# A change to a kernel

A Trainium2 kernel in Tile. Each change is traced through the code before it is run; then its result is given, and at the end why.

## The inputs

From the reference program:

~~~python
D_MODEL = 1024
BATCH = 1
SEQ = 2048
DEPTH = 2
CHUNK = 64
TM_HEAD = 64
TM_WIDTH = D_MODEL // 2
TM_HEADS = TM_WIDTH // TM_HEAD
TM_DECAY_RANK = 64
TM_AICL_RANK = 64
TM_LN_EPS = 64e-5
SC_WIDTH = D_MODEL // 2
SC_KERNEL = 3
CF_WIDTH = D_MODEL // 2
CF_KERNEL = 31
SSD_HEAD = 64
SSD_WIDTH = D_MODEL // 2
SSD_HEADS = SSD_WIDTH // SSD_HEAD
SSD_STATE = 128
SSD_GROUPS = 2
SSD_HPG = SSD_HEADS // SSD_GROUPS
SSD_CONV = 4
SSD_XBC = SSD_WIDTH + 2 * SSD_GROUPS * SSD_STATE
TM_COLS = 4 * TM_WIDTH + TM_DECAY_RANK + TM_AICL_RANK
SC_COLS = 4 * SC_WIDTH
EVEN_COLS = TM_COLS + SC_COLS
CF_COLS = 3 * CF_WIDTH
SSD_COLS = SSD_WIDTH + SSD_XBC + SSD_HEADS
ODD_COLS = CF_COLS + SSD_COLS
NORM_EPS = 1e-6
kernel_name = "hybrid_rwkv7_shortconv_conformer_ssd_trunk"
_first_inputs = setup_inputs
_narrow_inputs = setup_inputs
~~~

The reference program's inputs, by name, type and shape:

~~~text
x: float32 [1, 2048, 1024]
c: float32 [1, 1024]
ada_w: float32 [2, 1024, 3072]
ada_b: float32 [2, 3072]
norm_pre: float32 [2, 1024]
norm_post: float32 [2, 1024]
ev_w_in: float32 [1, 1024, 4224]
ev_w_out: float32 [1, 1024, 1024]
tm_mu: float32 [1, 2176]
tm_w0: float32 [1, 512]
tm_w2: float32 [1, 64, 512]
tm_a0: float32 [1, 512]
tm_a2: float32 [1, 64, 512]
tm_k_k: float32 [1, 8, 64]
tm_k_a: float32 [1, 8, 64]
tm_r_k: float32 [1, 8, 64]
tm_lnx_g: float32 [1, 512]
tm_lnx_b: float32 [1, 512]
sc_conv_w: float32 [1, 3, 512]
od_w_in: float32 [1, 1024, 3080]
od_w_out: float32 [1, 1024, 1024]
cf_conv_w: float32 [1, 31, 512]
cf_conv_b: float32 [1, 512]
cf_ln_g: float32 [1, 512]
cf_ln_b: float32 [1, 512]
ssd_conv_w: float32 [1, 4, 1024]
ssd_conv_b: float32 [1, 1024]
ssd_dt_bias: float32 [1, 8]
ssd_a_log: float32 [1, 8]
ssd_d: float32 [1, 8]
ssd_norm_g: float32 [1, 512]
~~~

## The kernel

This version passes the check below. Parts that the changes do not touch are left out, as marked.

~~~python
from contextlib import ExitStack
import numpy as np
import concourse.bass as bass
import concourse.tile as tile
from concourse import mybir
from concourse._compat import with_exitstack
F32 = mybir.dt.float32
F32R = mybir.dt.float32r
BF16 = mybir.dt.bfloat16
AF = mybir.ActivationFunctionType
ALU = mybir.AluOpType
AX = mybir.AxisListType
PSUM = bass.MemoryType.PSUM
DRAM = bass.MemoryType.DRAM
P = 128
D = 1024
KT = D // P
HALF = 1024
BL = 512
CH = 64
# ... lines 21 to 27 stand in the diff
_OFF = {}
_n = 0
for _name, _w in _COLS:
    _OFF[_name] = (_n, _n + _w)
    _n += _w
NCOL = _n
_CONST = [("ident", 128), ("maskbd", 128), ("onesbd", 128), ("tri", 128), ("parity", 2), ("xinit", 512)]
# ... lines 35 to 40 left out
def host_constants():
    c = np.zeros((P, NCONST + 512), np.float32)
    i = np.arange(P)
    c[:, slice(*_COFF["ident"])] = np.eye(P)
    s, t = i[:, None] % CH, np.arange(CH)[None, :]
    c[:, slice(*_COFF["maskbd"])] = np.concatenate([s < t, s <= t], 1)
    c[:, slice(*_COFF["onesbd"])] = i[:, None] // CH == i[None, :] // CH
    c[:, slice(*_COFF["tri"])] = i[:, None] <= i[None, :]
    dup = (i % 32) // 16
    c[:, slice(*_COFF["parity"])] = dup[:, None] == np.arange(2)[None, :]
    x = np.zeros((P, 16, 32), np.float32)
    for j in range(16):
        x[i, j, 2 * j + dup] = 1.0
    c[:, slice(*_COFF["xinit"])] = x.reshape(P, 512)
    return c
class Job:
    def __init__(self, load, evac, pre=None, mm=None):
        self.load, self.evac, self.pre, self.mm = load, evac, pre, mm
class Trunk:
# ... lines 60 to 89 stand in the diff
    def cst(self, name):
        lo, hi = _COFF[name]
        return self.cc[:, lo:hi]
    def setup(self):
        nc, I = self.nc, self.I
        self.cp = self.const.tile([P, NCOL], F32, name="cp")
        nc.sync.dma_start(out=self.cp, in_=I["cols"])
# ... lines 97 to 103 stand in the diff
            n[0] += w
            return d[:, n[0] - w:n[0]]
        V = nc.vector
        self.omu = take(17)
        V.tensor_scalar(out=self.omu, in0=self.col("mu"), scalar1=-1.0, scalar2=1.0, op0=ALU.mult, op1=ALU.add)
        self.hw0, self.ha0 = take(4), take(4)
        V.tensor_scalar(out=self.hw0, in0=self.col("w0"), scalar1=0.5, scalar2=None, op0=ALU.mult)
        V.tensor_scalar(out=self.ha0, in0=self.col("a0"), scalar1=0.5, scalar2=None, op0=ALU.mult)
        self.hka, self.omhka = take(4), take(4)
        V.tensor_scalar(out=self.hka, in0=self.col("k_a"), scalar1=0.5, scalar2=None, op0=ALU.mult)
        V.tensor_scalar(out=self.omhka, in0=self.col("k_a"), scalar1=-0.5, scalar2=1.0, op0=ALU.mult, op1=ALU.add)
        self.nkk = take(4)
        V.tensor_scalar(out=self.nkk, in0=self.col("k_k"), scalar1=-1.0, scalar2=None, op0=ALU.mult)
        self.lnxg8 = take(4)
        V.tensor_scalar(out=self.lnxg8, in0=self.col("lnx_g"), scalar1=8.0, scalar2=None, op0=ALU.mult)
        self.hsdb = take(8)
        V.tensor_scalar(out=self.hsdb, in0=self.col("sd_b"), scalar1=0.5, scalar2=None, op0=ALU.mult)
        self.hcfg, self.hcflb = take(4), take(4)
        V.tensor_scalar(out=self.hcfg, in0=self.col("cf_g"), scalar1=0.5, scalar2=None, op0=ALU.mult)
        V.tensor_scalar(out=self.hcflb, in0=self.col("cf_lb"), scalar1=0.5, scalar2=None, op0=ALU.mult)
        self.carry = self.const.tile([P, 17 + 8], F32, name="carry")
        V.memset(self.carry, 0.0)
        self.ones = self.const.tile([P, P], F32, name="ones")
# ... lines 127 to 163 stand in the diff
        for hb in range(2):
            ps = self.tr.tile([P, BL], F32, name="tr")
# ... lines 166 to 174 stand in the diff
        self.nc.scalar.copy(out=hi, in_=raw)
        (eng or self.nc.gpsimd).tensor_tensor(out=lo, in0=raw, in1=hi.bitcast(F32), op=ALU.subtract)
    def load_w(self, src, eng=None):
        r = self.raw(src)
        w = []
        for z in range(2):
            t = self.wp.tile([P, 2, BL], F32R, name="w")
            self.split(t[:, 0], t[:, 1], r[:, z * BL:(z + 1) * BL], eng)
            w.append(t)
        return lambda i, k: w[k // 4][:, i, (k % 4) * P:(k % 4 + 1) * P]
    def proj(self, ps, w, a):
        n = 0
        for k in range(KT):
            for i, j in ((0, 0), (0, 1), (1, 0)):
                self.nc.tensor.matmul(ps, lhsT=w(i, k), rhs=a[:, j, k * BL:(k + 1) * BL],
                                      start=(k == 0 and i + j == 0), stop=(k == KT - 1 and i == 1))
# ... lines 191 to 292 stand in the diff
        p = self.st
        self.SC = p.tile([P, 16, 2, P], F32, name="SC")
        self.AR = p.tile([P, 16, P], F32, name="AR")
        self.BKT = p.tile([P, 16, 2, CH], F32, name="BKT")
        self.UV = p.tile([P, 16, 2, CH], F32, name="UV")
        self.scal = p.tile([P, 16, 2], F32, name="scal")
# ... lines 299 to 309 left out
    def mixed(self, ps, ti, tag, bufs=1):
        nc = self.nc
        q = self.t.tile([P, BL + 1], F32, name="q", bufs=2)
        nc.scalar.activation(out=q[:, 1:BL + 1], in_=ps, func=AF.Copy, scale=self.col("mu", ti, ti + 1))
        nc.gpsimd.tensor_copy(q[:, 0:1], self.carry[:, ti:ti + 1])
        nc.gpsimd.tensor_copy(self.carry[:, ti:ti + 1], q[:, BL:BL + 1])
# ... lines 316 to 322 stand in the diff
        def evac_wda(bl, ps):
            self.wda[bl] = self.mixed(ps, 16, "wda", 2)
            A.activation(out=self.wda[bl][0:64], in_=self.wda[bl][0:64], func=AF.Tanh)
        jobs = [Job(W(16), evac_wda)]
# ... lines 327 to 333 stand in the diff
        t = self.t
        mult, add = ALU.mult, ALU.add
        R = (slice(0, 64), slice(64, 128))
        mask = self.cst("maskbd")
        pc = slice(p, p + 1)
        c3 = lambda ap: ap.rearrange("p (c t) -> p c t", t=CH)
        Pt, PI, E, kf, BK, bv, sg = ([None, None] for _ in range(7))
        cs = [slice(0, 8), slice(8, 16)]
        w2 = [None]
        def decay(bl):
            if bl == 0:
                w2[0] = t.tile([P, P], F32, name="w2a2")
                nc.sync.dma_start(out=w2[0], in_=self.I["w2a2"][:, p * P:(p + 1) * P])
            ps = self.tr.tile([P, BL], F32, name="tr")
            TE.matmul(ps, lhsT=w2[0][R[0]], rhs=self.wda[bl][R[0]], start=True, stop=True)
            lw = t.tile([P, BL], F32, name="tA")
            A.activation(out=lw, in_=ps, func=AF.Tanh, scale=0.5, bias=self.hw0[:, pc])
            V.tensor_scalar(out=lw, in0=lw, scalar1=-DECAY, scalar2=-DECAY, op0=mult, op1=add)
            V.tensor_tensor_scan(out=lw, data0=self.reset, data1=lw, initial=0.0, op0=mult, op1=add)
            ps = self.tr.tile([P, BL], F32, name="tr")
            TE.matmul(ps, lhsT=w2[0][R[1]], rhs=self.wda[bl][R[1]], start=True, stop=True)
            th = t.tile([P, BL], F32, name="tD", bufs=2)
            A.activation(out=th, in_=ps, func=AF.Tanh, scale=0.5, bias=self.ha0[:, pc])
            pt = t.tile([P, 8, CH + 1], F32, name="tP", bufs=2)
# ... lines 358 to 360 left out
            A.activation(out=pi, in_=lw, func=AF.Exp, scale=-1.0)
# ... lines 362 to 365 left out
        def evac_k(bl, ps):
            while self.chain_done < (bl + 1) * 8:
                self.tick()
# ... lines 369 to 373 left out
            bk = BK[bl] = t.tile([P, 8, P], F32, name="BK", bufs=2)
# ... lines 375 to 379 left out
            self.bg.append(norm(bl, kap))
        def norm(bl, kap):
            ps = self.tr.tile([P, 4, 2, CH], F32, name="tr")
            for q in range(4):
                TE.transpose(out=ps[:, q].rearrange("p r n -> p (r n)"), in_=kap[:, q * P:(q + 1) * P], identity=self.ident)
            yield
            sq = t.tile([P, 4, 2, CH], F32, name="tA")
            A.activation(out=sq, in_=ps, func=AF.Square)
            ss = self.small.tile([P, 4, 2], F32, name="kss")
            V.tensor_reduce(out=ss, in_=sq, axis=AX.X, op=add)
            V.tensor_scalar(out=ss, in0=ss, scalar1=1e-24, scalar2=None, op0=ALU.max)
            V.reciprocal(out=ss, in_=ss)
            for r in range(2):
                for par in range(2):
                    V.tensor_scalar(out=self.scal[R[1 - r], bl * 8 + par:bl * 8 + 8:2, r], in0=ss[R[par], :, r],
                                    scalar1=-0.5, scalar2=None, op0=mult)
            yield
        def evac_r(bl, ps):
            rm = self.mixed(ps, p, "tG", 2)
            V.tensor_tensor(out=self.AR[:, cs[bl], CH:P], in0=c3(rm), in1=Pt[bl][:, :, 1:CH + 1], op=mult)
            V.scalar_tensor_tensor(out=kf[bl], in0=rm, scalar=self.col("r_k", p, p + 1), in1=kf[bl], op0=mult, op1=mult)
            self.bg.append(scores(bl))
        def scores(bl):
            for c4 in range(2):
                pss = []
                for r in range(2):
                    ps = self.tr.tile([P, 4, P], F32, name="tr")
                    pss.append(ps)
                for c in range(4):
                    for r in range(2):
                        TE.matmul(pss[r][:, c], lhsT=BK[bl][R[r], c4 * 4 + c], rhs=self.AR[R[r], bl * 8 + c4 * 4 + c], start=True, stop=True)
# ... lines 411 to 417 left out
            pss = []
            for r in range(2):
                ps = self.tr.tile([P, 8, CH], F32, name="tr")
# ... lines 421 to 436 left out
            ps = self.tr.tile([P, BL], F32, name="tr")
# ... lines 438 to 441 left out
            ps = self.tr.tile([P, 4, 2, CH], F32, name="tr")
# ... lines 443 to 451 left out
            th = t.tile([P, BL], F32, name="tA")
# ... lines 453 to 457 left out
        for bl in range(2):
# ... lines 459 to 463 left out
    def inverse(self):
        nc = self.nc
        V, A, TE = nc.vector, nc.scalar, nc.tensor
# ... lines 467 to 469 left out
        mult, add = ALU.mult, ALU.add
        TT = t.tile([P, 32, 32], F32, name="BK", bufs=2)
        quad = [(1 - q // 2, q % 2, slice(q * 32, q * 32 + 32)) for q in range(4)]
        for hd, blk, rows in quad:
            src = SC[rows, :, hd, blk * 32:blk * 32 + 32].rearrange("p c t -> p t c").unsqueeze(2).broadcast_to([32, 32, 2, 16])
# ... lines 475 to 489 left out
        XF = t.tile([P, 32, 16, 2], F32, name="BK", bufs=2)
        V.tensor_tensor(out=XF, in0=X.rearrange("p j t -> p t j").unsqueeze(3).broadcast_to([P, 32, 16, 2]),
                        in1=self.cst("parity").unsqueeze(1).unsqueeze(1).broadcast_to([P, 32, 16, 2]), op=mult)
        XT = t.tile([P, 32, 2, 16], F32, name="BK", bufs=2)
        V.transpose(out=XT, in_=XF)
# ... lines 495 to 500 left out
        ps = self.tr.tile([P, 16, 32], F32, name="tr")
# ... lines 502 to 507 left out
        ps = self.tr.tile([P, 16, 32], F32, name="tr")
# ... lines 509 to 514 left out
    def wkv_chunk(self, p, c, yp):
        nc = self.nc
        V, A, G, TE = nc.vector, nc.scalar, nc.gpsimd, nc.tensor
        SC, AR, UV, BKT = self.SC, self.AR, self.UV, self.BKT
# ... lines 519 to 523 left out
        zp = self.ch.tile([P, CH], F32, name="ch")
# ... lines 525 to 530 left out
        up = self.ch.tile([P, CH], F32, name="ch")
# ... lines 532 to 537 left out
        sps = self.ch.tile([P, CH], F32, name="ch")
# ... lines 539 to 541 left out
        V.scalar_tensor_tensor(out=sn, in0=sps, scalar=PL, in1=sp, op0=ALU.mult, op1=ALU.add)
# ... lines 543 to 549 left out
    def wkv_out(self, h, p, bl, yp, bv, sg):
        nc = self.nc
        V, A, G, TE = nc.vector, nc.scalar, nc.gpsimd, nc.tensor
        add, mult = ALU.add, ALU.mult
# ... lines 554 to 556 left out
        m = self.small.tile([P, 8], F32, name="ym")
        V.tensor_reduce(out=m, in_=y, axis=AX.X, op=add)
        V.tensor_scalar(out=m, in0=m, scalar1=1.0 / CH, scalar2=None, op0=mult)
        V.tensor_tensor(out=y, in0=y, in1=m.unsqueeze(2).broadcast_to([P, 8, CH]), op=ALU.subtract)
        yield
        sq = self.t.tile([P, 8, CH], F32, name="tA")
        A.activation(out=sq, in_=y, func=AF.Square)
        v = self.small.tile([P, 8], F32, name="yv")
        V.tensor_reduce(out=v, in_=sq, axis=AX.X, op=add)
# ... lines 566 to 569 left out
        V.tensor_tensor(out=y, in0=y, in1=v.unsqueeze(2).broadcast_to([P, 8, CH]), op=mult)
        yield
        ps = self.tr.tile([P, BL], F32, name="tr")
        for q in range(4):
            TE.transpose(out=ps[:, q * P:(q + 1) * P], in_=y[:, 2 * q:2 * q + 2].rearrange("p a n -> p (a n)"), identity=self.ident)
        yield
        o = self.t.tile([P, BL], F32, name="yo", bufs=2)
        A.activation(out=o, in_=ps, func=AF.Identity, scale=self.lnxg8[:, p:p + 1], bias=self.col("lnx_b", p, p + 1))
        V.tensor_tensor(out=o, in0=o, in1=bv[bl], op=add)
        V.scalar_tensor_tensor(out=o, in0=o, scalar=0.5, in1=sg[bl], op0=mult, op1=mult)
# ... lines 580 to 583 left out
    def shortconv_jobs(self, h, g, W):
        nc = self.nc
        V, A, G = nc.vector, nc.scalar, nc.gpsimd
        add, mult = ALU.add, ALU.mult
        t = self.t
        hs, us = [None, None], [None, None]
        w = self.col("sc_w")
# ... lines 591 to 605 left out
        def evac_g(bl, ps):
            th = t.tile([P, BL], F32, name="tA")
            A.activation(out=th, in_=ps, func=AF.Tanh, scale=0.5)
# ... lines 609 to 612 left out
    def odd_setup(self):
        nc = self.nc
        V = nc.vector
        p = self.st
        mult = ALU.mult
        self.cfw = p.tile([P, 124], F32, name="cfw")
        V.tensor_scalar(out=self.cfw, in0=self.col("cf_w"), scalar1=0.5, scalar2=None, op0=mult)
        self.sdw = p.tile([P, 40], F32, name="sdw")
        V.tensor_scalar(out=self.sdw, in0=self.cp[:, _OFF["sd_w"][0]:_OFF["sd_b"][1]], scalar1=0.5, scalar2=None, op0=mult)
        self.na = p.tile([P, 8], F32, name="na")
        nc.scalar.activation(out=self.na, in_=self.col("a_log"), func=AF.Exp)
        V.tensor_scalar(out=self.na, in0=self.na, scalar1=-1.0, scalar2=None, op0=mult)
        self.ccf = p.tile([P, 4, 30], F32, name="ccf")
        V.memset(self.ccf, 0.0)
        self.csd = p.tile([P, 8, 3], F32, name="csd")
        V.memset(self.csd, 0.0)
# ... lines 629 to 635 stand in the diff
        jobs = [Job(self.load_dt, lambda bl, ps: self.evac_dt(b, st, ps), mm=self.mm_dt)]
        for g in range(2):
            jobs.append(Job(W(20 + g), lambda bl, ps, g=g: self.evac_xbc(4 + g, st, ps)))
        for g in range(2):
            jobs.append(Job(W(22 + g), lambda bl, ps, g=g: self.evac_xbc(6 + g, st, ps)))
        for j in range(4):
            jobs.append(Job(W(16 + j), lambda bl, ps, j=j: self.evac_xbc(j, st, ps)))
        for j in range(4):
            jobs.append(Job(W(12 + j), lambda bl, ps, j=j: self.evac_gate(st["sz"], j, ps, "sz")))
        cf = []
        for j in range(4):
            cf.append(Job(W(4 + j), lambda bl, ps, j=j: self.evac_glu(st, j, ps)))
            cf.append(Job(W(j), lambda bl, ps, j=j: self.evac_val(st, j, ps)))
        cg = [Job(W(8 + j), lambda bl, ps, j=j: self.evac_gate(st["cg"], j, ps, "cg")) for j in range(4)]
        def last(bl, ps, f=jobs[-1].evac):
            f(bl, ps)
            for q in range(4):
                self.bg.append(self.ssd_chunk(b, q, st))
        jobs[-1].evac = last
        def last(bl, ps, f=cg[-1].evac):
            f(bl, ps)
            self.bg.append(self.conf_out(b, st))
        cg[-1].evac = last
        return jobs + cf + cg
    def evac_gate(self, out, j, ps, tag):
        out[j] = th = self.t.tile([P, BL], F32, name=tag, bufs=4)
        self.nc.scalar.activation(out=th, in_=ps, func=AF.Tanh, scale=0.5)
        self.nc.vector.scalar_tensor_tensor(out=th, in0=th, scalar=1.0, in1=ps, op0=ALU.add, op1=ALU.mult)
    def evac_glu(self, st, g, ps):
        st["th"] = self.t.tile([P, BL], F32, name="tA")
        self.nc.scalar.activation(out=st["th"], in_=ps, func=AF.Tanh, scale=0.5)
    def evac_val(self, st, g, ps):
        nc = self.nc
        V, G = nc.vector, nc.gpsimd
        u = self.t.tile([P, BL + 30], F32, name="u", bufs=2)
        G.tensor_copy(u[:, 0:30], self.ccf[:, g])
        V.scalar_tensor_tensor(out=u[:, 30:BL + 30], in0=st["th"], scalar=1.0, in1=ps, op0=ALU.add, op1=ALU.mult)
        G.tensor_copy(self.ccf[:, g], u[:, BL:BL + 30])
        self.bg.append(self.conv31(st, g, u))
    def conv31(self, st, g, u):
        nc = self.nc
        V, A, G = nc.vector, nc.scalar, nc.gpsimd
        add, mult = ALU.add, ALU.mult
        w = lambda j: self.cfw[:, 4 * j + g:4 * j + g + 1]
        acc = st["co"][g] = self.t.tile([P, BL], F32, name="co", bufs=4)
        side = self.t.tile([P, BL], F32, name="cs")
        A.activation(out=acc, in_=u[:, 0:BL], func=AF.Identity, scale=w(0), bias=self.col("cf_b", g, g + 1))
        A.mul(out=side, in_=u[:, 1:BL + 1], mul=w(1))
        pool = list(range(2, 2 + POOL_TAPS))
        dve = list(range(2 + POOL_TAPS, 31))
        while dve:
# ... lines 687 to 689 left out
            if pool:
                j = pool.pop(0)
                pr = self.t.tile([P, BL], F32, name="pr", bufs=2)
                A.mul(out=pr, in_=u[:, j:j + BL], mul=w(j))
                G.tensor_tensor(out=side, in0=pr, in1=side, op=add)
            yield
        assert not pool
        V.tensor_tensor(out=acc, in0=acc, in1=side, op=add)
        yield
    def conf_out(self, b, st):
        nc = self.nc
        V, A, G, TE = nc.vector, nc.scalar, nc.gpsimd, nc.tensor
        add, mult = ALU.add, ALU.mult
# ... lines 703 to 705 left out
        for q in range(4):
            ps = self.tr.tile([P, BL], F32, name="tr")
            for g in range(4):
                TE.transpose(out=ps[:, g * P:(g + 1) * P], in_=co[g][:, q * P:(q + 1) * P], identity=self.ident)
            yield
            sts = self.small.tile([P, 6], F32, name="bst")
# ... lines 712 to 722 left out
            ps = self.tr.tile([P, BL], F32, name="tr")
# ... lines 724 to 726 left out
            w = t.tile([P, BL], F32, name="yo", bufs=2)
# ... lines 728 to 738 left out
        V, A, G = nc.vector, nc.scalar, nc.gpsimd
        add, mult = ALU.add, ALU.mult
# ... lines 741 to 752 left out
        V.scalar_tensor_tensor(out=acc, in0=th, scalar=1.0, in1=acc, op0=add, op1=mult)
# ... lines 754 to 760 left out
        ps = self.tr.tile([P, 4, P], F32, name="tr")
# ... lines 762 to 782 left out
    def evac_dt(self, b, st, ps):
        raw = self.t.tile([16, BL], F32, name="tA")
        self.nc.scalar.copy(out=raw, in_=ps[0:16])
        self.bg.insert(0, self.ssd_dt(b, st, raw))
    def ssd_dt(self, b, st, raw):
        nc = self.nc
        V, A, G, TE = nc.vector, nc.scalar, nc.gpsimd, nc.tensor
        add, mult = ALU.add, ALU.mult
        t = self.t
        ps = self.tr.tile([P, 4, 16], F32, name="tr")
# ... lines 793 to 799 left out
        V.tensor_tensor(out=z, in0=r[:, :, 0:8], in1=r[:, :, 8:16], op=add)
        V.tensor_tensor(out=z, in0=z, in1=self.col("dt_b").unsqueeze(1).broadcast_to([P, 4, 8]), op=add)
        V.scalar_tensor_tensor(out=u, in0=z, scalar=-1.0, in1=z, op0=mult, op1=ALU.max)
        A.activation(out=u, in_=u, func=AF.Exp, scale=-1.0)
        yield
        V.tensor_scalar(out=s, in0=u, scalar1=2.0, scalar2=None, op0=add)
        V.reciprocal(out=s, in_=s)
        V.tensor_tensor(out=u, in0=u, in1=s, op=mult)
        V.tensor_tensor(out=s, in0=u, in1=u, op=mult)
        V.tensor_scalar(out=h, in0=s, scalar1=1.0 / 17, scalar2=None, op0=mult)
# ... lines 810 to 812 left out
        V.scalar_tensor_tensor(out=h, in0=h, scalar=1.0, in1=u, op0=add, op1=mult)
        V.tensor_scalar(out=z, in0=z, scalar1=0.0, scalar2=None, op0=ALU.max)
        V.scalar_tensor_tensor(out=dt, in0=h, scalar=2.0, in1=z, op0=mult, op1=add)
        V.tensor_tensor(out=da, in0=dt, in1=self.na.unsqueeze(1).broadcast_to([P, 4, 8]), op=mult)
        yield
        ps = self.tr.tile([P, 4, 8], F32, name="tr")
        TE.matmul(ps, lhsT=self.cst("tri"), rhs=da, start=True, stop=True)
# ... lines 820 to 822 left out
        ps = self.tr.tile([32, P], F32, name="tr")
        TE.transpose(out=ps, in_=acs.rearrange("p c h -> p (c h)"), identity=self.ident)
        at = t.tile([32, P], F32, name="at")
# ... lines 826 to 832 left out
    def ssd_chunk(self, b, q, st):
        nc = self.nc
        V, A, G, TE = nc.vector, nc.scalar, nc.gpsimd, nc.tensor
        add, mult, sub = ALU.add, ALU.mult, ALU.subtract
        t = self.t
        dt, acs, el, ad, B, C, sz = (st[n] for n in ("dt", "acs", "el", "ad", "B", "C", "sz"))
        ts = slice(q * P, (q + 1) * P)
        hb = lambda ap, n=CH: ap.unsqueeze(2).broadcast_to([P, 8, n])
# ... lines 841 to 843 left out
        nc.sync.dma_start(out=rep, in_=ad[q * 8:(q + 1) * 8].unsqueeze(0).broadcast_to([P, 8, P]))
        ps = self.tr.tile([P, 4, P], F32, name="tr")
        for g in range(2):
            TE.matmul(ps[:, g], lhsT=B[g][:, ts], rhs=C[g][:, ts], start=True, stop=True)
            TE.transpose(out=ps[:, 2 + g], in_=B[g][:, ts], identity=self.ident)
        yield
        cb = t.tile([P, 2, P], F32, name="cb")
        V.tensor_tensor(out=cb, in0=ps[:, 0:2], in1=self.cst("tri").unsqueeze(1).broadcast_to([P, 2, P]), op=mult)
        BT = t.tile([P, 2, P], F32, name="BT")
        A.copy(out=BT, in_=ps[:, 2:4])
        cd = self.small.tile([P, 8], F32, name="cd")
        A.activation(out=cd, in_=rep[:, :, P - 1], func=AF.Exp)
        de = self.small.tile([P, 8], F32, name="de")
        V.tensor_tensor(out=de, in0=rep[:, :, P - 1], in1=acs[:, q], op=sub)
        A.activation(out=de, in_=de, func=AF.Exp)
        xd = t.tile([P, BL], F32, name="xd")
        V.tensor_tensor(out=h3(xd), in0=x, in1=hb(dt[:, q]), op=mult)
        yield
        xw = t.tile([P, BL], F32, name="xw")
        V.tensor_tensor(out=h3(xw), in0=h3(xd), in1=hb(de), op=mult)
# ... lines 864 to 868 left out
        for g in range(2):
            V.tensor_tensor(out=rep[:, 4 * g:4 * g + 4], in0=rep[:, 4 * g:4 * g + 4],
                            in1=cb[:, g:g + 1].broadcast_to([P, 4, P]), op=mult)
        yield
        sps = self.ch.tile([P, BL], F32, name="ch")
        for g in range(2):
            TE.matmul(sps[:, g * 256:(g + 1) * 256], lhsT=BT[:, g], rhs=xw[:, g * 256:(g + 1) * 256], start=True, stop=True)
        yo = self.yps.tile([P, BL], F32, name="yp")
        for g in range(2):
            TE.matmul(yo[:, g * 256:(g + 1) * 256], lhsT=C[g][:, ts], rhs=self.S[:, g * 256:(g + 1) * 256], start=True, stop=True)
# ... lines 879 to 883 left out
        V.tensor_tensor(out=h3(sn), in0=h3(self.S), in1=hb(cd), op=mult)
        V.tensor_tensor(out=sn, in0=sn, in1=sps, op=add)
        self.S = sn
        y = t.tile([P, BL], F32, name="sy")
        V.tensor_tensor(out=h3(y), in0=h3(yo), in1=hb(el[:, q]), op=mult)
        yield
        V.tensor_tensor(out=h3(xw), in0=x, in1=hb(self.col("sd_d")), op=mult)
        V.tensor_tensor(out=y, in0=y, in1=xw, op=add)
        V.tensor_tensor(out=y, in0=y, in1=yd, op=add)
        ps = self.tr.tile([P, BL], F32, name="tr")
        for j in range(4):
            TE.transpose(out=ps[:, j * P:(j + 1) * P], in_=sz[j][:, ts], identity=self.ident)
        yield
        V.tensor_tensor(out=y, in0=y, in1=ps, op=mult)
        sq = t.tile([P, BL], F32, name="th", bufs=2)
        ss = self.small.tile([P, 1], F32, name="ss")
        A.activation(out=sq, in_=y, func=AF.Square, accum_out=ss)
        self.rstd(ss, SSDW, 4e-6)
        yield
        yield
        V.tensor_scalar(out=y, in0=y, scalar1=ss, scalar2=None, op0=mult)
        yield
        ps = self.tr.tile([P, 4, P], F32, name="tr")
        for j in range(4):
            TE.transpose(out=ps[:, j], in_=y[:, j * P:(j + 1) * P], identity=self.ident)
        yield
        o = t.tile([P, 4, P], F32, name="yo", bufs=2)
        V.tensor_tensor(out=o, in0=ps, in1=self.col("sd_ng").unsqueeze(2).broadcast_to([P, 4, P]), op=mult)
        nc.sync.dma_start(out=self.y[1][b][:, 4:8, ts], in_=o)
        yield
SSDW = 512
POOL_TAPS = 9
def tile_trunk(ctx, tc, I, out, T):
# ... lines 917 to 964 stand in the diff
        "sd_b": col(a["ssd_conv_b"]), "sd_ng": col(a["ssd_norm_g"]), "dt_b": rep(a["ssd_dt_bias"]), "a_log": rep(a["ssd_a_log"]),
        "sd_d": rep(a["ssd_d"]),
    }
    f["cols"] = np.concatenate([parts[n] for n, _ in _COLS], 1)
    f["consts"] = host_constants()
    return {n: np.ascontiguousarray(v, dtype=np.float32) if v.dtype == np.float32 else v for n, v in f.items()}
def kernel(**inputs):
    import concourse.bacc as bacc
    from concourse.bass_utils import run_bass_kernel_spmd
    T = inputs["x"].shape[1]
    nc = bacc.Bacc("TRN2", target_bir_lowering=False, num_devices=1)
    arrays, I = {}, {}
    for n, v in lay_out(inputs).items():
        arrays[f"in_{n}_dram"] = v
        I[n] = nc.dram_tensor(f"in_{n}_dram", v.shape, mybir.dt.from_np(v.dtype), kind="ExternalInput").ap()
    out = nc.dram_tensor("out_0_dram", (T, D), F32, kind="ExternalOutput").ap()
    with tile.TileContext(nc) as tc, ExitStack() as ctx:
        tile_trunk(ctx, tc, I, out, T)
    r = run_bass_kernel_spmd(nc, [arrays], core_ids=[0])
    return r.results[0]["out_0_dram"].reshape(1, T, D)
~~~

## The check

Each version is built for the chip and then run in the instruction-level simulator with its race detector on. The run must end, and the outputs must be finite and agree with the reference within bounds. A version can fail by a data race, a semaphore race, a deadlock, NaN or inf, wrong values, a read of memory that it has not written, or a refusal by the build. The simulator fills memory that was never written with NaN and refuses most reads of bytes that still belong to an earlier tile. Tile gives a tile its slot at its first write; tiles of one tag take their slots in the order in which the code first writes them, while other ready work may be reordered; a deadlock over slots is found when the kernel is built.

## Change 1, to the kernel above

~~~diff
--- before.py
+++ after.py
@@ -21,7 +21,7 @@
 TM_TILES = 17
 DECAY = 0.5 * float(np.exp(-0.5))
 _COLS = [
-    ("ada_b", 48), ("norm_pre", 16), ("norm_post", 16), ("mu", 17), ("w0", 4), ("a0", 4), ("k_k", 4),
+    ("c", 8), ("ada_b", 48), ("norm_pre", 16), ("norm_post", 16), ("mu", 17), ("w0", 4), ("a0", 4), ("k_k", 4),
     ("k_a", 4), ("r_k", 4), ("lnx_g", 4), ("lnx_b", 4), ("sc_w", 12), ("cf_w", 124), ("cf_b", 4),
     ("cf_g", 4), ("cf_lb", 4), ("sd_w", 32), ("sd_b", 8), ("sd_ng", 4), ("dt_b", 8), ("a_log", 8), ("sd_d", 8),
 ]
@@ -60,30 +60,42 @@
     def __init__(self, ctx, tc, I, out, T, dbg=None):
         self.ctx, self.tc, self.nc, self.I, self.out, self.T = ctx, tc, tc.nc, I, out, T
         self.NH = T // HALF
-        self.bg = []
+        self.bg, self.urgent, self.slow = [], [], []
+        self.held = False
+        self.h, self.wo = {}, {}
         nc = self.nc
         pool = lambda n, b, **k: ctx.enter_context(tc.tile_pool(name=n, bufs=b, **k))
         self.const = pool("const", 1)
         self.act = pool("act", 2)
         self.wp = pool("wp", 4)
-        self.xp = pool("xp", 4)
+        self.xp = pool("xp", 2)
         self.small = pool("small", 3)
         self.pp = pool("pp", 3, space=PSUM)
         self.tr = pool("tr", 2, space=PSUM)
         self.ch = pool("ch", 1, space=PSUM)
         self.yps = pool("yps", 2, space=PSUM)
         self.dram = pool("dram", 1, space=DRAM)
-    def tick(self, n=1):
-        for _ in range(n):
-            if not self.bg:
-                return
+    def step(self, queue):
+        held = False
+        if queue:
             try:
-                next(self.bg[0])
+                held = next(queue[0])
             except StopIteration:
-                self.bg.pop(0)
-    def drain(self, gen=None):
-        while self.bg and (gen is None or gen in self.bg):
-            self.tick()
+                queue.pop(0)
+        return held
+    def side(self):
+        self.held = self.step(self.slow if self.held else self.urgent or self.slow)
+    def tick(self):
+        self.step(self.bg)
+        self.side()
+    def drain(self, *queues):
+        for queue in queues:
+            while queue:
+                self.step(queue)
+    def ready(self, made, key):
+        while key not in made:
+            self.side()
+        return made[key]
     def col(self, name, a=0, b=None):
         lo, hi = _OFF[name]
         return self.cp[:, lo + a:(hi if b is None else lo + b)]
@@ -97,7 +109,7 @@
         self.cc = self.const.tile([P, NCONST], F32, name="cc")
         nc.scalar.dma_start(out=self.cc, in_=I["consts"][:, :NCONST])
         self.ident = self.cst("ident")
-        d = self.const.tile([P, 80], F32, name="derived")
+        d = self.const.tile([P, 88], F32, name="derived")
         self.derived = d
         n = [0]
         def take(w):
@@ -127,37 +139,42 @@
         V.memset(self.ones, 1.0)
         self.nhalf = self.const.tile([P, 8], F32, name="nhalf")
         V.memset(self.nhalf, -0.5)
-        self.ada, self.gp = {}, {}
+        self.gp = {}
+        self.cact = take(8)
+        nc.scalar.activation(out=self.cact, in_=self.col("c"), func=AF.Tanh, scale=0.5)
+        V.scalar_tensor_tensor(out=self.cact, in0=self.cact, scalar=1.0, in1=self.col("c"), op0=ALU.add, op1=ALU.mult)
+        V.tensor_scalar(out=self.cact, in0=self.cact, scalar1=0.5, scalar2=None, op0=ALU.mult)
+        self.mod = [self.const.tile([P, 24], F32, name=f"mod{l}") for l in range(2)]
+        self.gs = [self.const.tile([P, 16], F32, name=f"gs{l}") for l in range(2)]
         self.yready = [0, 0]
         NBLK = self.T // BL
         self.y = [[self.dram.tile([P, KT, BL], F32, name=f"y{l}_{b}") for b in range(NBLK)] for l in range(2)]
         self.x1 = [self.dram.tile([P, D], F32, name=f"x1_{t}") for t in range(self.T // P)]
-    def modulation(self, l):
-        nc, I = self.nc, self.I
+    def mod_tile(self, l, j, r):
+        nc = self.nc
+        ps = self.ch.tile([P, 1], F32, name="ch")
+        for k in range(KT):
+            nc.tensor.matmul(ps, lhsT=r[:, k * P:(k + 1) * P], rhs=self.cact[:, k:k + 1], start=k == 0, stop=k == KT - 1)
+        m = self.mod[l][:, j:j + 1]
+        nc.vector.tensor_tensor(out=m, in0=ps, in1=self.col("ada_b", 24 * l + j, 24 * l + j + 1), op=ALU.add)
+        if 8 <= j < 16:
+            nc.vector.scalar_tensor_tensor(out=self.gs[l][:, j - 8:j - 7], in0=m, scalar=1.0,
+                                           in1=self.col("norm_pre", 8 * l + j - 8, 8 * l + j - 7), op0=ALU.add, op1=ALU.mult)
+        if j >= 16:
+            nc.vector.tensor_tensor(out=self.gs[l][:, j - 8:j - 7], in0=m, in1=self.col("norm_post", 8 * l + j - 16, 8 * l + j - 15),
+                                    op=ALU.mult)
+    def modulation(self, l, tiles, spread):
+        for j in tiles:
+            r = self.raw(self.I["ada_w"][l, j], "h")
+            for _ in range(spread):
+                yield True
+            self.mod_tile(l, j, r)
+            yield
+    def gate_row(self, l):
+        nc = self.nc
         V = nc.vector
-        crow = self.xp.tile([P, D], F32, name="x")
-        nc.sync.dma_start(out=crow, in_=I["c"][0:1, :].broadcast_to([P, D]))
-        cact = self.xp.tile([P, D], F32, name="x")
-        nc.scalar.activation(out=cact, in_=crow, func=AF.Tanh, scale=0.5)
-        V.scalar_tensor_tensor(out=cact, in0=cact, scalar=1.0, in1=crow, op0=ALU.add, op1=ALU.mult)
-        mod = self.const.tile([P, 24], F32, name=f"mod{l}")
-        for j in range(24):
-            at = self.xp.tile([P, D], F32, name="x") if l or j % 2 else self.t.tile([P, D], F32, name="BK", bufs=2)
-            nc.sync.dma_start(out=at, in_=I["ada_w"][l, j])
-            V.scalar_tensor_tensor(out=at, in0=at, scalar=0.5, in1=cact, op0=ALU.mult, op1=ALU.mult, accum_out=mod[:, j:j + 1])
-            yield
-        V.tensor_tensor(out=mod, in0=mod, in1=self.col("ada_b", 24 * l, 24 * l + 24), op=ALU.add)
-        shift = mod[:, 0:8]
-        gs = self.const.tile([P, 16], F32, name=f"gs{l}")
-        V.scalar_tensor_tensor(out=gs[:, 0:8], in0=mod[:, 8:16], scalar=1.0, in1=self.col("norm_pre", 8 * l, 8 * l + 8),
-                               op0=ALU.add, op1=ALU.mult)
-        V.tensor_tensor(out=gs[:, 8:16], in0=mod[:, 16:24], in1=self.col("norm_post", 8 * l, 8 * l + 8), op=ALU.mult)
-        self.ada[l] = (gs, shift)
-    def gate_row(self, l):
-        nc = self.nc
-        V = nc.vector
-        gs = self.ada[l][0]
-        dg = self.xp.tile([P, 8, P], F32, name="x")
+        gs = self.gs[l]
+        dg = self.xp.tile([P, 8, P], F32, name="h")
         V.tensor_tensor(out=dg, in0=self.ident.unsqueeze(1).broadcast_to([P, 8, P]),
                         in1=gs[:, 8:16].unsqueeze(2).broadcast_to([P, 8, P]), op=ALU.mult)
         gp = self.const.tile([P, D], F32, name="gp")
@@ -166,9 +183,10 @@
             for q in range(4):
                 nc.tensor.matmul(ps[:, q * P:(q + 1) * P], lhsT=self.ones, rhs=dg[:, hb * 4 + q], start=True, stop=True)
             V.tensor_copy(gp[:, hb * BL:(hb + 1) * BL], ps)
-        return gp
-    def raw(self, src):
-        r = self.xp.tile([P, D], F32, name="x")
+            yield True
+        self.gp[l] = gp
+    def raw(self, src, tag="x"):
+        r = self.xp.tile([P, D], F32, name=tag)
         self.nc.sync.dma_start(out=r if len(src.shape) == 2 else r.rearrange("p (k t) -> p k t", k=src.shape[1]), in_=src)
         return r
     def split(self, hi, lo, raw, eng=None):
@@ -191,102 +209,156 @@
                 n += 1
                 if n % 4 == 0:
                     self.tick()
-    def run_jobs(self, jobs, acts):
-        nxt = jobs[0].load()
-        for n, job in enumerate(jobs):
-            w, nxt = nxt, None
-            for bl, a in enumerate(acts):
-                if job.pre:
-                    job.pre(bl)
-                ps = self.pp.tile([P, BL], F32, name="pp")
-                if bl == 0 and n + 1 < len(jobs):
-                    nxt = jobs[n + 1].load()
-                (job.mm or self.proj)(ps, w, a)
-                job.evac(bl, ps)
-    def hblock(self, l, b):
-        nc = self.nc
-        gs, shift = self.ada[l]
+    def run_jobs(self, jobs, acts, freed):
+        N, B = len(jobs), len(acts)
+        if B == 1:
+            order = [(n, 0) for n in range(N)]
+        else:
+            order = [(n, bl) for m in range(2, N - 2) for n, bl in ((m, 0), (m, 1))]
+            pair = lambda n: [(n, 0), (n + 1, 0), (n, 1), (n + 1, 1)]
+            order = pair(0) + order + pair(N - 2)
+        w, todo, uses, left = {}, list(range(N)), [B] * N, [N] * B
+        for n, bl in order:
+            job = jobs[n]
+            if n not in w:
+                w[n] = jobs[todo.pop(0)].load()
+            a = self.ready(self.h, acts[bl])
+            if job.pre:
+                job.pre(bl)
+            ps = self.pp.tile([P, BL], F32, name="pp")
+            if todo and len(w) < 2:
+                w[todo[0]] = jobs[todo.pop(0)].load()
+            (job.mm or self.proj)(ps, w[n], a)
+            uses[n] -= 1
+            if not uses[n]:
+                del w[n]
+            left[bl] -= 1
+            if not left[bl]:
+                freed(bl)
+            job.evac(bl, ps)
+    def norm_rows(self, x):
+        nc = self.nc
+        ss = self.small.tile([P, 1], F32, name="ss")
+        ss2 = self.small.tile([P, 2], F32, name="ss2")
+        sq = self.t.tile([P, BL], F32, name="tA")
+        for z in range(2):
+            nc.scalar.activation(out=sq, in_=x[:, z * BL:(z + 1) * BL], func=AF.Square, accum_out=ss2[:, z:z + 1])
+        nc.vector.tensor_tensor(out=ss, in0=ss2[:, 0:1], in1=ss2[:, 1:2], op=ALU.add)
+        self.rstd(ss, D, 1e-6)
+        nc.vector.tensor_scalar(out=x, in0=x, scalar1=ss, scalar2=None, op0=ALU.mult)
+    def to_columns(self, l, a, xs, d0, nd, off):
+        nc = self.nc
+        n = len(xs) * P
+        ps = self.tr.tile([P, BL], F32, name="tr")
+        for dd in range(nd):
+            for q, x in enumerate(xs):
+                nc.tensor.transpose(out=ps[:, dd * n + q * P:dd * n + (q + 1) * P], in_=x[:, (d0 + dd) * P:(d0 + dd + 1) * P],
+                                    identity=self.ident)
+        for dd in range(nd):
+            d = d0 + dd
+            tmp = self.t.tile([P, n], F32, name="yo", bufs=2)
+            nc.scalar.activation(out=tmp, in_=ps[:, dd * n:(dd + 1) * n], func=AF.Identity,
+                                 scale=self.gs[l][:, d:d + 1], bias=self.mod[l][:, d:d + 1])
+            o = slice(d * BL + off, d * BL + off + n)
+            nc.vector.tensor_copy(a[:, 0, o], tmp)
+            nc.vector.tensor_tensor(out=a[:, 1, o], in0=tmp, in1=a.bitcast(F32)[:, 0, o], op=ALU.subtract)
+    def x_rows(self, l, t, x):
+        self.nc.sync.dma_start(out=x, in_=self.I["x"][t * P:(t + 1) * P] if l == 0 else self.x1[t])
+        return x
+    def hblock(self, l, b, spread=1):
+        a = None
+        for half in range(2):
+            xs = [self.x_rows(l, b * 4 + half * 2 + q, self.xp.tile([P, D], F32, name="h")) for q in range(2)]
+            yield True
+            for x in xs:
+                self.norm_rows(x)
+            for _ in range(spread):
+                yield True
+            if a is None:
+                a = self.act.tile([P, 2, KT * BL], F32R, name="act")
+            for g in range(4):
+                self.to_columns(l, a, xs, 2 * g, 2, half * 256)
+                for _ in range(spread):
+                    yield True
+        self.h[l, b] = a
+    def first_block(self):
+        xs = [self.x_rows(0, t, self.t.tile([P, D], F32, name="x0", bufs=4)) for t in range(4)]
+        r = {}
+        for d in range(KT):
+            for j in (8 + d, d):
+                r[j] = self.t.tile([P, D], F32, name="ada", bufs=16)
+                self.nc.sync.dma_start(out=r[j], in_=self.I["ada_w"][0, j])
+        for x in xs:
+            self.norm_rows(x)
         a = self.act.tile([P, 2, KT * BL], F32R, name="act")
-        for half in range(2):
-            xs = []
-            for q in range(2):
-                t = b * 4 + half * 2 + q
-                x = self.xp.tile([P, D], F32, name="x")
-                nc.sync.dma_start(out=x, in_=self.I["x"][t * P:(t + 1) * P] if l == 0 else self.x1[t])
-                ss = self.small.tile([P, 1], F32, name="ss")
-                sq = self.t.tile([P, BL], F32, name="tA")
-                ss2 = self.small.tile([P, 2], F32, name="ss2")
-                for z in range(2):
-                    nc.scalar.activation(out=sq, in_=x[:, z * BL:(z + 1) * BL], func=AF.Square, accum_out=ss2[:, z:z + 1])
-                nc.vector.tensor_tensor(out=ss, in0=ss2[:, 0:1], in1=ss2[:, 1:2], op=ALU.add)
-                self.rstd(ss, D, 1e-6)
-                nc.vector.tensor_scalar(out=x, in0=x, scalar1=ss, scalar2=None, op0=ALU.mult)
-                xs.append(x)
-            for g in range(4):
-                ps = self.tr.tile([P, BL], F32, name="tr")
-                for dd in range(2):
-                    for q in range(2):
-                        nc.tensor.transpose(out=ps[:, dd * 256 + q * P:dd * 256 + (q + 1) * P],
-                                            in_=xs[q][:, (2 * g + dd) * P:(2 * g + dd + 1) * P], identity=self.ident)
-                for dd in range(2):
-                    d = 2 * g + dd
-                    tmp = self.t.tile([P, 256], F32, name="yo", bufs=2)
-                    nc.scalar.activation(out=tmp, in_=ps[:, dd * 256:(dd + 1) * 256], func=AF.Identity,
-                                         scale=gs[:, d:d + 1], bias=shift[:, d:d + 1])
-                    o = d * BL + half * 256
-                    nc.vector.tensor_copy(a[:, 0, o:o + 256], tmp)
-                    nc.vector.tensor_tensor(out=a[:, 1, o:o + 256], in0=tmp, in1=a.bitcast(F32)[:, 0, o:o + 256], op=ALU.subtract)
-        return a
+        for d in range(KT):
+            for j in (8 + d, d):
+                self.mod_tile(0, j, r[j])
+            self.to_columns(0, a, xs, d, 1, 0)
+        self.h[0, 0] = a
     def rstd(self, ss, n, eps):
         nc = self.nc
         nc.gpsimd.tensor_scalar(out=ss, in0=ss, scalar1=1.0 / n, scalar2=eps, op0=ALU.mult, op1=ALU.add)
         nc.gpsimd.tensor_tensor(out=ss, in0=ss, in1=self.nhalf[:, 0:1], op=ALU.pow)
-    def out_proj(self, l, tiles):
-        nc, I = self.nc, self.I
+    def w_out(self, l, dh, spread=0):
+        w = self.act.tile([P, 2, KT * BL], F32R, name="act")
+        for k in range(0, KT, 2):
+            s = slice(k * BL, (k + 2) * BL)
+            r = self.raw(self.I["w_out"][l, dh][:, s], "h")
+            for _ in range(spread):
+                yield True
+            self.split(w[:, 0, s], w[:, 1, s], r, self.nc.vector)
+            self.wo[l, dh] = w
+            for kk in (k, k + 1):
+                self.wo[l, dh, kk] = w
+            yield
+    def out_proj(self, l, order, freed):
+        nc = self.nc
         V = nc.vector
-        if l not in self.gp:
-            self.gp[l] = self.gate_row(l)
-        gp = self.gp[l]
-        ws = []
-        for dh in range(2):
-            w = self.act.tile([P, 2, KT * BL], F32R, name="act")
-            for k in range(0, KT, 2):
-                s = slice(k * BL, (k + 2) * BL)
-                self.split(w[:, 0, s], w[:, 1, s], self.raw(I["w_out"][l, dh][:, s]), V)
-            ws.append(w)
-        tiles = list(tiles)
-        def load(t):
+        gp = self.ready(self.gp, l)
+        tiles = list(range(self.T // P))
+        y, pss, uses = {}, {}, [0, 0]
+        def load():
+            t = tiles.pop(0)
             while self.yready[l] <= t:
                 self.tick()
             b, o = t // 4, (t % 4) * P
-            return self.load_w(self.y[l][b][:, :, o:o + P])
-        nxt = load(tiles[0])
-        for t in tiles:
-            y = nxt
-            x = self.xp.tile([P, D], F32, name="x")
-            nc.sync.dma_start(out=x, in_=I["x"][t * P:(t + 1) * P] if l == 0 else self.x1[t])
-            pss = []
-            ss2 = self.small.tile([P, 2], F32, name="ss2")
-            for dh in range(2):
-                if dh == 1 and t != tiles[-1]:
-                    nxt = load(t + 1)
-                ps = self.pp.tile([P, BL], F32, name="pp")
-                for k in range(KT):
-                    for i, j in ((0, 0), (0, 1), (1, 0)):
-                        nc.tensor.matmul(ps, lhsT=y(i, k), rhs=ws[dh][:, j, k * BL:(k + 1) * BL],
-                                         start=(k == 0 and i + j == 0), stop=(k == KT - 1 and i == 1))
-                    if k % 2:
-                        self.tick()
-                sq = self.t.tile([P, BL], F32, name="tA")
-                nc.scalar.activation(out=sq, in_=ps, func=AF.Square, accum_out=ss2[:, dh:dh + 1])
-                pss.append(ps)
+            y[t] = self.load_w(self.y[l][b][:, :, o:o + P])
+        load()
+        for t, dh in order:
+            if t not in y:
+                load()
+            ps = self.pp.tile([P, BL], F32, name="pp")
+            if tiles and len(y) < 2:
+                load()
+            for k in range(KT):
+                w = self.ready(self.wo, (l, dh, k))
+                for i, j in ((0, 0), (0, 1), (1, 0)):
+                    nc.tensor.matmul(ps, lhsT=y[t](i, k), rhs=w[:, j, k * BL:(k + 1) * BL],
+                                     start=(k == 0 and i + j == 0), stop=(k == KT - 1 and i == 1))
+                if k % 2:
+                    self.tick()
+            uses[dh] += 1
+            if uses[dh] == self.T // P:
+                freed(dh)
+            if dh == 0:
+                ss2 = self.small.tile([P, 2], F32, name="ss2")
+                pss[t] = [ss2]
+            pss[t].append(ps)
+            sq = self.t.tile([P, BL], F32, name="tA")
+            nc.scalar.activation(out=sq, in_=ps, func=AF.Square, accum_out=pss[t][0][:, dh:dh + 1])
+            if dh == 0:
+                continue
+            del y[t]
+            ss2, *ps = pss.pop(t)
+            x = self.x_rows(l, t, self.xp.tile([P, D], F32, name="x"))
             ss = self.small.tile([P, 1], F32, name="ss")
             V.tensor_tensor(out=ss, in0=ss2[:, 0:1], in1=ss2[:, 1:2], op=ALU.add)
             self.rstd(ss, D, 1e-6)
-            for dh in range(2):
+            for z in range(2):
                 o = self.t.tile([P, BL], F32, name="yo", bufs=2)
-                V.scalar_tensor_tensor(out=o, in0=pss[dh], scalar=ss, in1=gp[:, dh * BL:(dh + 1) * BL], op0=ALU.mult, op1=ALU.mult)
-                nc.gpsimd.tensor_tensor(out=x[:, dh * BL:(dh + 1) * BL], in0=x[:, dh * BL:(dh + 1) * BL], in1=o, op=ALU.add)
+                V.scalar_tensor_tensor(out=o, in0=ps[z], scalar=ss, in1=gp[:, z * BL:(z + 1) * BL], op0=ALU.mult, op1=ALU.mult)
+                nc.gpsimd.tensor_tensor(out=x[:, z * BL:(z + 1) * BL], in0=x[:, z * BL:(z + 1) * BL], in1=o, op=ALU.add)
             nc.sync.dma_start(out=self.x1[t] if l == 0 else self.out[t * P:(t + 1) * P], in_=x)
     def even_setup(self):
         nc = self.nc
@@ -316,7 +388,7 @@
         o = self.t.tile([P, BL], F32, name=tag, bufs=bufs)
         nc.vector.scalar_tensor_tensor(out=o, in0=ps, scalar=self.omu[:, ti:ti + 1], in1=q[:, 0:BL], op0=ALU.mult, op1=ALU.add)
         return o
-    def even(self, h, acts):
+    def even(self, h, acts, freed):
         A = self.nc.scalar
         W = lambda ti: (lambda: self.load_w(self.I["w_in0"][ti]))
         self.wda = [None, None]
@@ -327,7 +399,7 @@
         for g in range(4):
             jobs += self.rwkv_jobs(h, g, W)
             jobs += self.shortconv_jobs(h, g, W)
-        self.run_jobs(jobs, acts)
+        self.run_jobs(jobs, acts, freed)
     def rwkv_jobs(self, h, p, W):
         nc = self.nc
         V, A, G, TE = nc.vector, nc.scalar, nc.gpsimd, nc.tensor
@@ -629,7 +701,7 @@
         s = p.tile([P, BL], F32, name="S", bufs=2)
         V.memset(s, 0.0)
         self.S = s
-    def odd(self, b, a):
+    def odd(self, b):
         W = lambda ti: (lambda: self.load_w(self.I["w_in1"][ti]))
         st = {"B": [None] * 2, "C": [None] * 2, "sz": [None] * 4, "co": [None] * 4, "cg": [None] * 4}
         st["xT"] = self.t.tile([P, 4, BL], F32, name="xT")
@@ -917,48 +989,59 @@
     k = Trunk(ctx, tc, I, out, T)
     k.setup()
     NH = T // HALF
+    NB = T // BL
+    with ExitStack() as e:
+        k.t = e.enter_context(tc.tile_pool(name="start", bufs=1))
+        k.first_block()
     with ExitStack() as e:
         k.st = e.enter_context(tc.tile_pool(name="st0", bufs=1))
         k.t = e.enter_context(tc.tile_pool(name="t0", bufs=1))
         k.even_setup()
-        for _ in k.modulation(0):
-            pass
+        k.urgent.append(k.hblock(0, 1))
+        k.slow += [k.modulation(0, range(16, 24), 6), k.gate_row(0), k.modulation(1, range(24), 6)]
         for h in range(NH):
-            acts = [k.hblock(0, 2 * h), k.hblock(0, 2 * h + 1)]
-            k.even(h, acts)
-        k.out_proj(0, range(T // P))
-        for _ in k.modulation(1):
-            pass
-        k.drain()
+            k.even(h, [(0, 2 * h), (0, 2 * h + 1)],
+                   lambda bl: k.urgent.append(k.hblock(0, 2 * h + 2 + bl) if h + 1 < NH else k.w_out(0, bl)))
+        k.drain(k.slow)
+        n = T // P
+        k.out_proj(0, [(t, dh) for t in range(n - 2) for dh in range(2)] + [(t, dh) for dh in range(2) for t in (n - 2, n - 1)],
+                   lambda dh: (k.slow if dh else k.urgent).append(k.hblock(1, dh, 8 * dh or 1)))
+        k.drain(k.urgent, k.bg)
     with ExitStack() as e:
         k.st = e.enter_context(tc.tile_pool(name="st1", bufs=1))
         k.t = e.enter_context(tc.tile_pool(name="t1", bufs=1))
         k.odd_setup()
-        for b in range(T // BL):
-            a = k.hblock(1, b)
-            k.run_jobs(k.odd(b, a), [a])
-        k.out_proj(1, range(T // P))
-        k.drain()
+        k.slow.append(k.gate_row(1))
+        for b in range(NB):
+            def freed(bl):
+                if b + 2 < NB:
+                    k.slow.append(k.hblock(1, b + 2, 8))
+                elif b + 2 == NB:
+                    k.slow.append(k.w_out(1, 0, 8))
+                else:
+                    k.urgent.append(k.w_out(1, 1))
+            k.run_jobs(k.odd(b), [(1, b)], freed)
+        k.out_proj(1, [(t, dh) for t in range(n) for dh in range(2)], lambda dh: None)
+        k.drain(k.bg)
     return k
 def lay_out(inputs):
     a = {n: np.asarray(v) for n, v in inputs.items()}
     f = {}
     f["x"] = np.ascontiguousarray(a["x"][0])
-    f["c"] = a["c"]
-    f["ada_w"] = np.ascontiguousarray(a["ada_w"].transpose(0, 2, 1)).reshape(2, 24, P, D)
-    w = a["ev_w_in"][0]
-    f["w_in0"] = np.ascontiguousarray(w.reshape(KT, P, w.shape[1] // P, P).transpose(2, 1, 0, 3)).reshape(-1, P, D)
+    tiles = lambda w: np.ascontiguousarray(w.reshape(KT, P, w.shape[1] // P, P).transpose(2, 1, 0, 3)).reshape(-1, P, D)
+    f["ada_w"] = np.stack([tiles(w) for w in a["ada_w"]])
+    f["w_in0"] = tiles(a["ev_w_in"][0])
     w = a["od_w_in"][0]
     pad = np.zeros((D, 112), np.float32)
     w = np.concatenate([w, w[:, -8:], pad], 1)
-    f["w_in1"] = np.ascontiguousarray(w.reshape(KT, P, w.shape[1] // P, P).transpose(2, 1, 0, 3)).reshape(-1, P, D)
+    f["w_in1"] = tiles(w)
     w = np.stack([a["ev_w_out"][0], a["od_w_out"][0]])
     f["w_out"] = np.ascontiguousarray(w.reshape(2, KT, P, 2, BL).transpose(0, 3, 2, 1, 4)).reshape(2, 2, P, KT * BL)
     f["w2a2"] = np.concatenate([a["tm_w2"][0], a["tm_a2"][0]], 0)
     col = lambda v: np.ascontiguousarray(np.asarray(v).reshape(-1, P).T)
     rep = lambda v: np.ascontiguousarray(np.broadcast_to(np.asarray(v).reshape(1, -1), (P, np.asarray(v).size)))
     parts = {
-        "ada_b": col(a["ada_b"]), "norm_pre": col(a["norm_pre"]), "norm_post": col(a["norm_post"]), "mu": col(a["tm_mu"]),
+        "c": col(a["c"]), "ada_b": col(a["ada_b"]), "norm_pre": col(a["norm_pre"]), "norm_post": col(a["norm_post"]), "mu": col(a["tm_mu"]),
         "w0": col(a["tm_w0"]), "a0": col(a["tm_a0"]), "k_k": col(a["tm_k_k"]), "k_a": col(a["tm_k_a"]), "r_k": col(a["tm_r_k"]),
         "lnx_g": col(a["tm_lnx_g"]), "lnx_b": col(a["tm_lnx_b"]), "sc_w": col(a["sc_conv_w"]), "cf_w": col(a["cf_conv_w"]),
         "cf_b": col(a["cf_conv_b"]), "cf_g": col(a["cf_ln_g"]), "cf_lb": col(a["cf_ln_b"]), "sd_w": col(a["ssd_conv_w"]),
~~~

### Trace

1. The diff, hunk by hunk.
- `_COLS` gains `("c", 8)`, so `cp` grows 32 bytes per partition.
- `__init__`: queues `bg`, `urgent`, `slow`; flag `held`; `xp` bufs 4 to 2, now with tags "x" and "h". `step`, `side` and `ready` are new; `tick` and `drain` are rewritten.
- `derived` goes 80 to 88 columns.
- `setup`, `mod_tile`, `modulation`: `cact`, per-layer `mod` and `gs`, modulation by matmul into PSUM tag "ch", input tiles of tag "h".
- `gate_row`: `dg` takes tag "h", yields True, sets `self.gp[l]`. `raw` takes a tag.
- `run_jobs` gets a new order. `hblock` becomes a generator. `norm_rows`, `to_columns`, `first_block`, `w_out` are new; `out_proj` walks an order.
- `even` and `odd` change signatures. `tile_trunk` gets a "start" pool and queue pushes. `lay_out` retiles `ada_w` and moves `c` into `cols`.

2. Modulation arithmetic. Does the matmul give the same numbers? `tiles(w)` puts `w[k*128+p, j*128+m]` at tile j, partition p, column k*128+m. The matmul over k with `rhs=self.cact[:, k:k + 1]` contracts p and k, and `col(a["c"])` holds c[k*128+p] at (p, k). Output partition m is channel j*128+m, as the old `mod[:, j]` was. `cact` is 0.5*(1+tanh(c/2))*c, written before use. `gs` index j-8 covers 0..7 for j 8..15 and 8..15 for j 16..23; the `norm_pre` and `norm_post` offsets match. The values agree.

3. Operands. The new matmul is [128,128] by [128,1] into one bank. The DVE add takes one PSUM input and one SBUF column, within the one-PSUM-input rule. `take` in the printed lines sums to 57, plus 8 is 65, under 88.

4. Space in "start". x0 is 4 x 4 KiB = 16, ada 16 x 4 = 64, tA 2, yo 4: 86 KiB. With act 64, xp 16, wp 16 and constants near 10, about 192 KiB. The Trainium skill gives about 208 KiB usable, so this is not close.

5. `first_block`. For d=0 it calls `mod_tile(0, 8, ..)`, then `mod_tile(0, 0, ..)`, then `to_columns(0, a, xs, 0, 1, 0)`. The columns `gs[0][:, 0]` and `mod[0][:, 0]` are written before the read; d=7 uses j=15 and 7 likewise. Four transposes of 128 columns fill exactly one bank. All 16 "ada" tiles have own slots. `self.h[0, 0]` is set, with one act slot used.

6. `run_jobs`, weights. At (0,0) it loads 0 and 1; (1,0) and (0,1) load nothing; `del w[0]`; (1,1) loads 2. In the middle, (m,0) loads m+1. At (N-2,0) it loads N-1. There are never more than two sets, or four wp tiles. `decay(1)` at (1,1) follows `evac_wda(1)` at (0,1). The job lists of lines 453-457 and 609-612 are left out, so the pairing of the last jobs cannot be checked in full.

7. Side queues. The key line is `self.held = self.step(self.slow if self.held else self.urgent or self.slow)`. Initially urgent = [`hblock(0, 1)`], slow = [`modulation(0, range(16, 24), 6)`, `gate_row(0)`, `modulation(1, ...)`]. `hblock` always yields True, so after each urgent step the next call goes to slow. Is that harmless while `hblock` holds both "h" slots?

The order of `side` calls is fixed, whether they come from `tick` or `ready`. Call the urgent steps U and the modulation tiles M.
- U1: loads xs0 and xs1, which take both "h" slots. True.
- M16: seven slow steps (`raw(..., "h")`, six True yields, then `mod_tile`, None).
- U2 `norm_rows`; M17. U3 g=0; M18. U4; M19. U5; M20. U6 g=3; M21.
- U7: second half, loads xs2 and xs3. M22. U8 norm; M23. U9 g=0.
- The next slow step ends `modulation`: StopIteration, held False. U10 g=1, True.
- Slow step G1: `gate_row(0)` makes `dg` (tag "h") and a "tr" tile written by matmuls with `rhs=dg[:, hb * 4 + q]`. G2 makes the second "tr" tile. The end step sets held False.
- U11 g=2, U12 g=3, U13 sets `self.h[0, 1]`, with one tile of `modulation(1, ...)` after U11 and one after U12.

8. First half, tested for a cycle. M16's tile waits for xs0 or xs1, whose last readers are U6's transposes. U3 to U6 need "tr" slots, and no M uses "tr", so they can run ahead of M16 by reordering. M16's "ch" tile is held back, but no transposes of `hblock` depend on it. Columns of `gs` and `mod` written by M16 (8 and 16) are different bytes from the ones U3 reads. So the first half resolves, if only late: M16 to M21 run after U6, then xs2 and xs3 get their slots.

9. Second half. The "h" order is xs2, xs3, M22, M23, dg. With two slots, M22 needs xs2 or xs3 released. The loop `for g in range(4): self.to_columns(l, a, xs, ...)` reads both tiles in U11 and U12, so neither is free before U12's transposes. `dg` comes after M22 in tag order, so `dg` cannot be written before U12; it also reads `gs[:, 8:16]`, which M22 and M23 write.

The "tr" order is U10, G1, G2, U11, U12. G1's tile is first written by a matmul that reads `dg`. U11's `ps = self.tr.tile(...)` is first written after G1's and G2's. Hence:
- G1 tr write needs dg.
- dg needs M22, which needs xs2 or xs3 released.
- That release needs the U11 and U12 transposes.
- Those need their tr tiles, which come after G1's.

The cycle closes. Reordering of other ready work does not break it, since its edges are tag orders, slot releases or reads of written data.

10. Could bg work alter it? Job (0,0) gives six ticks and (1,0) six more; then `self.ready(self.h, acts[bl])` at (0,1) spins `side` only until U13. Other tr tiles may come in between, but the relative order of G1 and U11 stays. Nothing is pushed to urgent before then, since `freed` runs only when `left[bl]` reaches 0, far later. Python itself does not hang, because tracing goes on; the blockage is in slots.

11. Remaining places. In layer 0's `out_proj` the last four visits hold three pp tiles: (n-2,0), (n-1,0), (n-2,1). The fourth takes the slot freed when t=n-2 is finished, so this fits. Two live `ss2` tiles out of three leave one for `norm_rows`. The single "gp" slot is rewritten by `gate_row(1)` only in the second phase, after the readers of layer 0. The lambdas over `h` evaluate in the same trip.

12. Weighing. Numbers, operands and space appear sound. The certain fault on every schedule is step 9: slow work needing "h" and "tr" is traced between urgent `hblock` steps that still hold both "h" slots. The forecast is a slot deadlock, found while the kernel is built. The remaining doubt is how strictly the tag order binds.

Verdict before the run: it deadlocks (chance of passing: 10 in 100).

### Result

The version deadlocked.

~~~text
DeadlockException: Deadlock detected!
Tile tP_2189 (needed by I-2190, InstMemset from kernel.py::430) is waiting for a slot of tag 'tP' (without tag= or offset=, a tile's tag is its name) of pool 't0' (bufs=2); all of that tag's slots are held by tP_555, tP_949.
Tile x_1159 (needed by I-1160, InstDMACopy from kernel.py::190) is waiting for a slot of tag 'x' (without tag= or offset=, a tile's tag is its name) of pool 'xp' (bufs=2); all of that tag's slots are held by x_1011, x_535.
Tile w_537 (needed by I-538, InstTensorCopy from kernel.py::193) is waiting for a slot of tag 'w' (without tag= or offset=, a tile's tag is its name) of pool 'wp' (bufs=4); all of that tag's slots are held by w_483, w_486, w_492, w_495.
Tile w2a2_2177 (needed by I-2178, InstDMACopy from kernel.py::418) is waiting for a slot of tag 'w2a2' (without tag= or offset=, a tile's tag is its name) of pool 't0' (bufs=1); all of that tag's slots are held by w2a2_543.
Tile h_755 (needed by I-756, InstDMACopy from kernel.py::190) is waiting for a slot of tag 'h' (without tag= or offset=, a tile's tag is its name) of pool 'xp' (bufs=2); all of that tag's slots are held by h_751, h_753.
If the tiles on a line above must be live at the same time, raise bufs= for their tag or give some of them another tag.
  line 1064, in kernel: with tile.TileContext(nc) as tc, ExitStack() as ctx:
~~~

## Trying a fix

Step 9 found this: tile h_755 is M22, waiting while h_751 and h_753, which are xs2 and xs3, keep both "h" slots. The boolean in `side` sends a held urgent block to `slow`. It must remember which queue yielded True and resume that queue.

~~~diff
--- before.py
+++ after.py
@@ -85,5 +85,6 @@
         return held
     def side(self):
-        self.held = self.step(self.slow if self.held else self.urgent or self.slow)
+        queue = self.held or self.urgent or self.slow
+        self.held = queue if self.step(queue) else False
     def tick(self):
         self.step(self.bg)
~~~

After U1 the urgent queue is resumed until `hblock(0, 1)` ends, so no modulation tile or `dg` is traced between its steps and the cycle of step 9 cannot form. A held slow generator is also finished before urgent work starts. A queue emptied by `drain` is false, so a stale reference falls through. No space is added. The remaining risk is a second slot cycle over "tA", "yo" or "tr" in left-out lines, which the first deadlock hid. Chance of passing: 77 in 100.

The patched version deadlocked.

~~~text
DeadlockException: Deadlock detected!
Tile tP_2062 (needed by I-2063, InstMemset from kernel.py::431) is waiting for a slot of tag 'tP' (without tag= or offset=, a tile's tag is its name) of pool 't0' (bufs=2); all of that tag's slots are held by tP_624, tP_806.
Tile w_606 (needed by I-607, InstTensorCopy from kernel.py::194) is waiting for a slot of tag 'w' (without tag= or offset=, a tile's tag is its name) of pool 'wp' (bufs=4); all of that tag's slots are held by w_483, w_486, w_492, w_495.
Tile x_1019 (needed by I-1020, InstDMACopy from kernel.py::191) is waiting for a slot of tag 'x' (without tag= or offset=, a tile's tag is its name) of pool 'xp' (bufs=2); all of that tag's slots are held by x_604, x_869.
[cut]
~~~

### A second try, on top of the first

The first "h" cycle no longer shows; the visible message, cut at its end, exposes a second fault. In the added line `w[todo[0]] = jobs[todo.pop(0)].load()` Python evaluates the right side first. At (0,0) it loads job 1 but files it under key 2. At (1,0) key 1 is missing, so job 2 is loaded as `w[1]`: a third set. w_483 and w_486 belong to job 0, w_492 and w_495 to job 1, and w_606 to that third set, with x_604 as its input. Releasing job 0 needs (0,1) and `h[0, 1]`, likely blocked behind the evacuation of (1,0) over "tA" in left-out lines. Step 6 missed this key order. The repair must pop the number once and use it for both key and job. The other printed `pop` calls store no shifted key.

~~~diff
--- before.py
+++ after.py
@@ -229,5 +229,6 @@
             ps = self.pp.tile([P, BL], F32, name="pp")
             if todo and len(w) < 2:
-                w[todo[0]] = jobs[todo.pop(0)].load()
+                m = todo.pop(0)
+                w[m] = jobs[m].load()
             (job.mm or self.proj)(ps, w[n], a)
             uses[n] -= 1
~~~

Each job now gets its own weights. (1,0) and (0,1) load nothing, (1,1) loads job 2 after job 0 is deleted, and at most two sets, four "w" tiles, are live. The weight wait in front of the projection of (1,0) disappears, and with it the route back to `h[0, 1]`. The change adds no tile. The remaining doubt is a third slot cycle in the odd half or in `out_proj`, which neither run may have reached. Chance of passing: 77 in 100.

The patched version passed the check.

The run confirms both patches together for the check, not on a chip; the second was not tested alone. They cure the deadlock, giving up the modulation steps between those of an urgent block. "A held slow generator is also finished" is false: `modulation` yields plainly after each tile, so urgent work can start there. "likely blocked behind the evacuation" guessed at left-out lines; the printed "pp" order already closes that loop. Nor was the weight fault hidden until the second message: in the first, `w_537` already waits for the same four slots, `w_483`, `w_486`, `w_492` and `w_495`.

## Why change 1 failed

Both faults break one rule: a first write must not wait for a release that can come only after a later first write of the same tag. The order within a tag comes from the check's text; that a slot stays held until its tile's last reader is inferred from the messages' "held by" lists.

For the weights the link is "pp". The tile of (0,1) is first written after that of (1,0), whose projection reads the third set; yet that set needs the slots that (0,1) releases. The evaluation order that misfiled it is a rule of Python.

Before the change, `run_jobs` kept one `w` and one `nxt` with no keys, and finished both visits of a job before the next. `hblock` ran whole, with modulation traced before it, so no modulation tile came between its rows and their last readers.

The run with only `side` mended still deadlocked, so the weights alone suffice. The "h" loop alone was not run.

On a chip. The build stops while the instructions are being ordered, so no program exists and nothing reaches a chip.

The trace in hindsight. The forecast was right, but half the cause was missed. Step 9 holds: its "h" and "tr" loop fits the first message, although that names neither `dg` nor a "tr" tile. It was not the whole fault, for the version with `side` mended deadlocked too.

Step 6 is false: "(1,0) and (0,1) load nothing" and "There are never more than two sets, or four wp tiles". At (1,0) a load occurs, making three sets and six tiles. Its "(1,1) loads 2" is false too: two keys remain there, so nothing loads. "In the middle, (m,0) loads m+1" holds, but for even m under key m+2 and for odd m under key m.

Step 12's "Numbers, operands and space appear sound" is false as well: under the wrong keys job 1's visits read job 2's weights and job 2's visits read job 1's, so the values would be wrong even with enough slots. The patched version has neither loop.

To carry over. Where a prefetch both indexes and pops one list in a single assignment, evaluate right side then target and recount live sets against `bufs`. Where generators share a tag, list its tiles in traced order and check that no holder's last reader waits behind a later request.
